# One transformer layer: four gated mixing branches, then a gated feed-forward

A Trainium2 kernel in Tile, and a series of changes to it. Each change is traced through the code, then its result is given.

The kernel normalises and transposes a 512 by 1024 input, keeps it as high and low `F32R` halves, and forms each large product in `mm3` from three matmuls per contraction step. `branches` traces a convolution, a recurrent, a differential-attention and a dilated-attention branch, and `gates` adds each one, scaled by a tanh gate, into `merged`; an output projection and the feed-forward follow. In the mixing phase PSUM is divided by tag: "g" with two slots for most of the large products, "s" with two, "o" with three and "u" with one for the branches' own work. Most weights rotate through two slots, and GPSIMD issues many of the DMAs, among them those that spill through DRAM tiles. Data waits and slot waits come from tracked accesses to tiles, while `place`, `behind` and `issue_after` only add issue-order edges that carry no wait.

## The inputs

The reference program's inputs, by name, type and shape:

~~~text
x: float32 [1, 512, 1024]
norm_mix_pre: float32 [1, 1024]
norm_mix_post: float32 [1, 1024]
norm_ffn_pre: float32 [1, 1024]
norm_ffn_post: float32 [1, 1024]
w_in: float32 [1, 1024, 8704]
gate_bias: float32 [1, 4096]
rwkv_mu: float32 [1, 1024]
rwkv_w0: float32 [1, 256]
rwkv_w_up: float32 [1, 64, 256]
rwkv_a0: float32 [1, 256]
rwkv_a_up: float32 [1, 64, 256]
rwkv_g_up: float32 [1, 128, 256]
rwkv_k_k: float32 [1, 256]
rwkv_k_a: float32 [1, 256]
rwkv_r_k: float32 [1, 4, 64]
rwkv_ln_g: float32 [1, 256]
rwkv_ln_b: float32 [1, 256]
diff_lam_q1: float32 [1, 32]
diff_lam_k1: float32 [1, 32]
diff_lam_q2: float32 [1, 32]
diff_lam_k2: float32 [1, 32]
diff_subln_g: float32 [1, 64]
conv_dw_w: float32 [1, 31, 1, 256]
conv_dw_b: float32 [1, 256]
conv_ln_g: float32 [1, 256]
conv_ln_b: float32 [1, 256]
w_branch: float32 [1, 4, 256, 1024]
w_out: float32 [1, 1024, 1024]
ffn_w_gate: float32 [1, 1024, 2816]
ffn_w_up: float32 [1, 1024, 2816]
ffn_w_down: float32 [1, 2816, 1024]
~~~

## The kernel

This version passes the check below. Parts that the changes do not touch are left out, as marked.

~~~python
import math
from contextlib import ExitStack, nullcontext
import numpy as np
import concourse.bass as bass
import concourse.tile as tile
from concourse import mybir
from concourse.masks import make_identity
F32 = mybir.dt.float32
F32R = mybir.dt.float32r
AF = mybir.ActivationFunctionType
ALU = mybir.AluOpType
AX = mybir.AxisListType
PSUM = bass.MemoryType.PSUM
DRAM = bass.MemoryType.DRAM
S, D, NT, KD = 512, 1024, 4, 8
RT = 6
WB = 2
WR = 2
PACE = (60, 20, 8, 16, 16)
HELD = ("out0_0", "out0_1", "fg0", "fu0", "fg1")
FN = (80, 90)
PLACE = (("diff_k0", 16), ("diff_k1", 23), ("gate07", 0), ("dil_k10", 23), ("dil_q12", 6), ("dil_q00", 22), ("gate21", 20))
FH = 3
PRI = 3000
DFF, NFF = 2816, 22
DECAY = 0.606531
BIG = 1e30
VEC = [("gate_bias", 32), ("mu", 8), ("w0", 2), ("a0", 2), ("k_k", 2), ("k_a", 2), ("r_k", 2),
# ... lines 29 to 33 left out
NVEC = _o
ROWS = [("mix_post", 1024), ("ffn_post", 1024),
# ... lines 36 to 40 left out
CONV_A, CONV_B = 4096, 4352
DIL_Q, DIL_K, DIL_V = 1024, 1792, 2560
DIFF_Q, DIFF_K, DIFF_V = 3328, 3584, 3840
GATE = 4608
PIECES = {}
_W = [0]
def _piece(name, width):
    PIECES[name] = (_W[0], width)
    _W[0] += 128 * width
CM = {}
TM = {}
def _cm(name, col):
    CM[name] = col
    _piece(name, 1024)
def _tm(name, col):
    for _i in range(2):
        TM[f"{name}_{_i}"] = (col, _i)
        _piece(f"{name}_{_i}", 1024)
# ... lines 59 to 85 left out
def kern(tc, A):
    nc = tc.nc
    W = A["wblk"]
    with ExitStack() as ctx:
        cp = ctx.enter_context(tc.tile_pool(name="const", bufs=1))
        wp = ctx.enter_context(tc.tile_pool(name="wts", bufs=2))
        hp_ = ctx.enter_context(tc.tile_pool(name="hT", bufs=1))
        ident = cp.tile([128, 128], F32, name="ident")
        make_identity(nc, ident)
        vec = cp.tile([128, NVEC], F32, name="vec")
        half_neg = cp.tile([128, 16], F32, name="half_neg")
        nc.vector.memset(half_neg, -0.5)
        def V(name, i):
            return vec[:, VOFF[name] + i:VOFF[name] + i + 1]
        def row_bc(pool, name, eng):
            w = dict(ROWS)[name]
            t = pool.tile([128, w], F32, name=f"row_{name}")
            eng.dma_start(out=t, in_=A["rows"][0:1, ROFF[name]:ROFF[name] + w].to_broadcast([128, w]))
            return t
        early, splits, first_split, held = {}, {}, {}, {}
        def wload(name, offset=None, own=None):
# ... lines 107 to 111 left out
            with tc.high_priority(offset=offset):
                raw = wp.tile([128, 1280], F32, tag="raw", name=f"wr_{name}", bufs=WR)
# ... lines 114 to 116 left out
                if own:
                    hi, lo = held[name] = tuple(own.tile([128, w], F32R, name=f"{p}_{name}") for p in ("wh", "wl"))
                else:
                    hi = wp.tile([128, 1280], F32R, tag="whi", name=f"wh_{name}", bufs=WB)
                    lo = wp.tile([128, 1280], F32R, tag="wlo", name=f"wl_{name}", bufs=WB)
# ... lines 122 to 128 left out
            return hi, lo
        def split_from(ps, hi, lo):
            with tc.high_priority(offset=PRI):
                nc.scalar.copy(out=hi, in_=ps)
                nc.vector.tensor_tensor(out=lo, in0=ps, in1=hi.bitcast(F32), op=ALU.subtract)
        def hold(again, *names):
            for n in names:
                if again:
                    early[n] = held.pop(n)
                else:
                    held[n] = wload(n)
        products, starts, later = [], {}, {}
        def behind(ins, product):
            tc.add_manual_dep(ins, product.name, mybir.DependencyInfo(mybir.DependencyClass.NoSync, mybir.DependencyReason.DATA), reason="order")
        def place(what, name, n):
            for ins in later[what] if isinstance(later[what], list) else [later[what]]:
                behind(ins, products[starts[name] + n])
        def mm3(ps, a, b, first, last):
            for i, j in ((0, 0), (0, 1), (1, 0)):
                ins = nc.tensor.matmul(out=ps, lhsT=a[i], rhs=b[j], start=first and i + j == 0, stop=last and i == 1)
                products.append(ins.ins)
        h_hi = hp_.tile([128, KD, S], F32R, name="h_hi", tag="h_hi")
        h_lo = hp_.tile([128, KD, S], F32R, name="h_lo", tag="h_lo")
        def cm_gemm(ps, name, hh=(h_hi, h_lo), halves=(slice(0, S),)):
            w = wload(name)
            starts.setdefault(name, len(products))
            for ts_ in halves:
                for k in range(KD):
                    c = slice(k * 128, k * 128 + 128)
                    mm3(ps[:, ts_], (w[0][:, c], w[1][:, c]), (hh[0][:, k, ts_], hh[1][:, k, ts_]), k == 0, k == KD - 1)
            return w
        HALF = (slice(0, 256), slice(256, 512))
        def tm_gemm(ps, name, hh=(h_hi, h_lo)):
            for i in range(2):
                w = wload(f"{name}_{i}")
                starts[f"{name}_{i}"] = len(products)
                for t in range(NT):
                    tt = slice(t * 128, (t + 1) * 128)
                    for kk in range(4):
                        k = i * 4 + kk
                        c = slice(kk * 256, (kk + 1) * 256)
                        mm3(ps[t // 2][:, t % 2, :], (hh[0][:, k, tt], hh[1][:, k, tt]), (w[0][:, c], w[1][:, c]),
                            k == 0 and t % 2 == 0, k == KD - 1 and t % 2 == 1)
        pows, scaled = [], []
        def rstd_of(pool, var, n, scale, eps, name):
            m = pool.tile([128, n], F32, name=f"{name}_m", tag=f"rs_m{n}", bufs=2)
            nc.vector.tensor_scalar(out=m, in0=var, scalar1=scale, scalar2=eps, op0=ALU.mult, op1=ALU.add)
            r = pool.tile([128, n], F32, name=f"{name}_r", tag=f"rs_r{n}", bufs=2)
            pows.append(nc.gpsimd.tensor_tensor(out=r, in0=m, in1=half_neg[:, :n], op=ALU.pow))
            return r
        def norm_rows(xt, ts_, pool, pref, nj):
            xn = []
            for t in ts_:
                junk = pool.tile([128, D], F32, name=f"{pref}j{t}", tag=f"n_j{t % nj}", bufs=1)
                ssq = pool.tile([128, 1], F32, name=f"{pref}s{t}", tag="n_s", bufs=4)
                nc.scalar.activation(out=junk, in_=xt(t), func=AF.Square, accum_out=ssq)
                r = rstd_of(pool, ssq, 1, 1.0 / D, 1e-6, f"{pref}{t}")
                scaled.append((nc.gpsimd if pref == "hn" and t > 1 else nc.vector).tensor_scalar(out=junk, in0=xt(t), scalar1=r, scalar2=0.0, op0=ALU.mult, op1=ALU.add).ins)
                xn.append(junk)
            return xn
        def norm_transpose(xn, hf, gain, ps, hh, pref, tags):
            tk = HALF[hf]
            trs = []
            for q in range(4):
                tag = tags[q % len(tags)]
                p = ps.tile([128, 2, 256], F32, name=f"{pref}p{hf}{q}", tag=tag[0], bufs=tag[1])
# ... lines 195 to 206 left out
        with ExitStack() as mx:
            mp = mx.enter_context(tc.tile_pool(name="mix", bufs=1, reuse_waits="tile"))
            with ExitStack() as bx:
                ps = bx.enter_context(tc.tile_pool(name="ps", bufs=1, space=PSUM))
                def gps(name):
                    return ps.tile([128, S], F32, name=name, tag="g", bufs=2)
                def sps(shape, name):
                    return ps.tile(shape, F32, name=name, tag="s", bufs=2)
                def ops(shape, name):
                    return ps.tile(shape, F32, name=name, tag="o", bufs=3)
                merged = hp_.tile([128, KD, S], F32, name="merged", tag="merged")
                def y_tiles(n):
                    return (mp.tile([128, 2, S], F32R, name=f"y_hi{n}", tag=f"y_hi{n in (0, 1)}"),
                            mp.tile([128, 2, S], F32R, name=f"y_lo{n}", tag=f"y_lo{n in (0, 1)}"))
                with tc.tile_pool(name="start", bufs=1) as sp:
                    with tc.high_priority():
                        xts = [sp.tile([128, D], F32, name=f"xt{t}") for t in range(NT)]
                        for t in range(2):
                            tc.keep_in_program_order(nc.sync.dma_start(out=xts[t], in_=A["x"][t * 128:(t + 1) * 128, :]))
                        tc.keep_in_program_order(nc.sync.dma_start(out=vec, in_=A["vec"]))
                    early["conv_b0"] = wload("conv_b0")
                    with tc.high_priority():
                        for t in range(2, NT):
                            tc.keep_in_program_order(nc.sync.dma_start(out=xts[t], in_=A["x"][t * 128:(t + 1) * 128, :]))
                        xn = norm_rows(lambda t: xts[t], range(NT), sp, "hn", 4)
                        behind(first_split["conv_b0"], scaled[1])
                        for hf in range(2):
                            if hf:
                                early["conv_a0"] = wload("conv_a0", PRI + 500)
                            norm_transpose(xn[2 * hf:2 * hf + 2], hf, "mix_pre", ps, (h_hi, h_lo), "hn", (("s", 2), ("o", 3)))
                def ups(shape, name):
                    return ps.tile(shape, F32, name=name, tag="u", bufs=1)
                after_norm = pows[-1].ins
                env = dict(hold=hold, pows=pows, behind=behind, place=place, later=later, after_norm=after_norm, products=products, wx=wx, splits=splits, ups=ups, nc=nc, tc=tc, A=A, vec=vec, HALF=HALF, ps=ps, gps=gps, sps=sps, ops=ops, cm_gemm=cm_gemm, tm_gemm=tm_gemm,
                           wload=wload, V=V, row_bc=row_bc, rstd_of=rstd_of, ident=ident, cp=cp, mp=mp, split_from=split_from,
                           y_tiles=y_tiles, half_neg=half_neg, mm3=mm3)
                first = [True]
                def gates(n, y, hold=()):
                    yh, yl = y
                    for d in range(KD):
                        if d < len(hold):
                            wload(hold[d], own=env["ew"])
                        g = gps(f"g{n}{d}")
                        w = cm_gemm(g, f"gate{n}{d}")
                        th = mp.tile([128, S], F32, name=f"th{n}{d}", tag="th", bufs=2)
                        with tc.high_priority(offset=PRI):
                            nc.scalar.activation(out=th, in_=g, func=AF.Tanh, bias=hb[:, n * 8 + d:n * 8 + d + 1], scale=0.5)
                        p = gps(f"p{n}{d}")
                        for kk in range(2):
                            c = slice((8 + kk) * 128, (9 + kk) * 128)
                            mm3(p, (w[0][:, c], w[1][:, c]), (yh[:, kk, :], yl[:, kk, :]), kk == 0, kk == 1)
                        with tc.high_priority(offset=PRI):
                            if first[0]:
                                nc.vector.scalar_tensor_tensor(out=merged[:, d, :], in0=th, scalar=1.0, in1=p, op0=ALU.add, op1=ALU.mult)
                            else:
                                nc.vector.scalar_tensor_tensor(out=th, in0=th, scalar=1.0, in1=p, op0=ALU.add, op1=ALU.mult)
                                nc.vector.tensor_tensor(out=merged[:, d, :], in0=merged[:, d, :], in1=th, op=ALU.add)
                    first[0] = False
                hb = cp.tile([128, 32], F32, name="hb")
                with tc.issue_after(after_norm):
                    nc.gpsimd.tensor_scalar(out=hb, in0=vec[:, 0:32], scalar1=0.5, scalar2=0.0, op0=ALU.mult, op1=ALU.add)
                branches(env, gates)
            mx.close()
            x1 = hp_.tile([128, NT, D], F32, name="x1", tag="merged")
            ps = ctx.enter_context(tc.tile_pool(name="ps2", bufs=1, space=PSUM, reuse_waits="tile"))
            with ExitStack() as ox:
                op = ox.enter_context(tc.tile_pool(name="outp", bufs=1, side="right", reuse_waits="tile"))
                gpost = row_bc(op, "mix_post", nc.gpsimd)
                ots = [op.tile([128, 2, D], F32, name=f"ot{hf}", tag="ot", bufs=1) for hf in range(2)]
                xrs = [op.tile([128, 2, D], F32, name=f"xr{hf}", tag="xr", bufs=1) for hf in range(2)]
                oss = op.tile([128, NT, 4], F32, name="oss")
                fnt, done = [], []
                mh = op.tile([128, KD, S], F32R, name="mh")
                ml = op.tile([128, KD, S], F32R, name="ml")
# ... lines 281 to 284 left out
                for hf in range(2):
                    xr, ot = xrs[hf], ots[hf]
                    nc.gpsimd.dma_start(out=xr, in_=A["x"][256 * hf:256 * hf + 256].rearrange("(t p) d -> p t d", p=128))
                    for j in range(4):
                        p = [ps.tile([128, 256], F32, name=f"wo{hf}{j}{tt}", tag="g", bufs=6) for tt in range(2)]
# ... lines 290 to 299 left out
                        with tc.high_priority(offset=PRI):
                            cj = slice(j * 256, (j + 1) * 256)
                            for tt in range(2):
                                t = 2 * hf + tt
                                nc.vector.tensor_tensor(out=ot[:, tt, cj], in0=p[tt], in1=gpost[:, cj], op=ALU.mult)
                                jk = op.tile([128, 256], F32, name=f"jk{j}{t}", tag="jk", bufs=2)
                                nc.scalar.activation(out=jk, in_=p[tt], func=AF.Square, accum_out=oss[:, t, j:j + 1])
                    with tc.high_priority(offset=PRI):
                        for t in (2 * hf, 2 * hf + 1):
                            s1 = op.tile([128, 1], F32, name=f"os1{t}", tag="os1", bufs=2)
# ... lines 310 to 314 left out
        with ExitStack() as fx:
            pool = lambda name: fx.enter_context(tc.tile_pool(name=name, bufs=1, reuse_waits="tile"))
            fp = pool("ffn")
            fh, fl = [None] * NFF, [None] * NFF
            def gate_up(f, ts_, name, own):
                n = ts_.stop - ts_.start
                if fh[f] is None:
                    fh[f] = own.tile([128, S], F32R, name=f"fh{f}")
                    fl[f] = own.tile([128, S], F32R, name=f"fl{f}")
                g = ps.tile([128, S], F32, name=f"fg{name}", tag="g", bufs=6)
                cm_gemm(g, f"fg{f}", halves=(ts_,))
                sg = fp.tile([128, S], F32, name=f"sg{name}", tag="sg", bufs=2)
                with tc.high_priority(offset=PRI):
                    nc.scalar.activation(out=sg[:, :n], in_=g[:, ts_], func=AF.Silu)
                u = ps.tile([128, S], F32, name=f"fu{name}", tag="g", bufs=6)
# ... lines 330 to 347 left out
            acc = [[ps.tile([128, 512], F32, name=f"dn{t}{q}", tag="g" if t else "t", bufs=6 if t else 2) for q in range(2)] for t in range(NT)]
            def down(f, w, t, qs=(0, 1)):
                tt = slice(t * 128, (t + 1) * 128)
                for q in qs:
                    c = slice(q * 512, q * 512 + 512)
                    mm3(acc[t][q], (fh[f][:, tt], fl[f][:, tt]), (w[0][:, c], w[1][:, c]), f == 0, f == NFF - 1)
# ... lines 354 to 358 left out
            for t in range(NT):
                ss = fp2.tile([128, 3], F32, name=f"fss{t}", tag="fss", bufs=4)
                yo = fp2.tile([128, D], F32, name=f"yo{t}", tag="yo", bufs=4)
                for q in range(2):
# ... lines 363 to 365 left out
                    jk = fp.tile([128, 512], F32, name=f"fjk{t}{q}", tag="sg", bufs=2)
# ... lines 367 to 369 left out
                r = fp2.tile([128, 1], F32, name=f"fo_r{t}", tag="fo_r", bufs=4)
# ... lines 371 to 379 left out
def y_split(E, y, m, z, half):
    nc = E["nc"]
    nc.scalar.activation(out=y[0][:, m, :], in_=z, func=AF.Copy, scale=half)
    nc.vector.scalar_tensor_tensor(out=y[1][:, m, :], in0=z, scalar=half, in1=y[0][:, m, :].bitcast(F32), op0=ALU.mult, op1=ALU.subtract)
def conv_gemm(E, pool):
    nc, gps = E["nc"], E["gps"]
    u = pool.tile([128, 2, 30 + S], F32, name="cv_u", tag="cv_u")
    nc.gpsimd.memset(u[:, :, 0:30], 0.0)
    for m in range(2):
        pb, pa = gps(f"cvb{m}"), gps(f"cva{m}")
        th = pool.tile([128, S], F32, name=f"cv_th{m}", tag="cv_t", bufs=2)
# ... lines 391 to 401 left out
def conv_chain(E, pool, u):
    nc, V = E["nc"], E["V"]
    wh = pool.tile([128, 62], F32, name="cv_w")
    nc.vector.tensor_scalar(out=wh, in0=E["vec"][:, VOFF["dw"]:VOFF["dw"] + 62], scalar1=0.5, scalar2=0.0, op0=ALU.mult, op1=ALU.add)
    acc = pool.tile([128, 2, S], F32, name="cv_acc")
# ... lines 407 to 414 left out
def conv_tail(E, pool, acc):
    nc, V, ident, sps = E["nc"], E["V"], E["ident"], E["sps"]
    mv = pool.tile([128, NT, 2], F32, name="cv_mv")
    yt = pool.tile([128, NT, 256], F32, name="cv_yt", tag="cv_u")
# ... lines 419 to 426 left out
    st = pool.tile([128, NT, 6], F32, name="cv_st")
# ... lines 428 to 434 left out
    hg = pool.tile([128, 4], F32, name="cv_hg")
    nc.vector.tensor_scalar(out=hg, in0=E["vec"][:, VOFF["cln_g"]:VOFF["cln_g"] + 4], scalar1=0.5, scalar2=0.0, op0=ALU.mult, op1=ALU.add)
    y = E["y_tiles"](3)
    for m in range(2):
# ... lines 439 to 442 left out
        z = pool.tile([128, S], F32, name=f"cv_z{m}", tag="cv_t", bufs=2)
# ... lines 444 to 448 left out
def spill(E, pool, p, name, dst):
    nc = E["nc"]
    parts = [pool.tile([128, S], F32R, name=f"{name}{i}", tag=f"spill{i}", bufs=2) for i in range(2)]
    E["split_from"](p, parts[0], parts[1])
    for i in range(2):
        nc.gpsimd.dma_start(out=dst[i], in_=parts[i])
def diff_gemm(E, pool):
    nc, gps = E["nc"], E["gps"]
    out = {}
    for nm in ("q", "k"):
        out[nm] = E["dram"].tile([2, 2, 128, S], F32R, name=f"df_d{nm}")
        for m in range(2):
            p = gps(f"df{nm}{m}")
            E["cm_gemm"](p, f"diff_{nm}{m}")
            spill(E, pool, p, f"df_{nm}{m}", out[nm][:, m])
    v = pool.tile([128, NT, 256], F32, name="df_v")
    p = [gps(f"dfv{q}").rearrange("p (a b) -> p a b", a=2) for q in range(2)]
    E["tm_gemm"](p, "diff_v")
    with E["tc"].high_priority(offset=PRI):
        for q in range(2):
# ... lines 469 to 472 left out
def diff_chain(E, pool, X):
    nc, tc, ident, sps, pps, ops = E["nc"], E["tc"], E["ident"], E["ops"], E["sps"], E["ups"]
    cs = float(np.float32(32.0 ** -0.5))
    with E["tc"].high_priority(offset=PRI), E["tc"].issue_after(E["after_norm"]):
        lam = E["row_bc"](pool, "lam", nc.gpsimd)
    ls = pool.tile([128, 2], F32, name="df_ls")
    lj = pool.tile([128, 32], F32, name="df_lj")
    for i in range(2):
        nc.vector.tensor_tensor_reduce(out=lj, in0=lam[:, i * 64:i * 64 + 32], in1=lam[:, i * 64 + 32:i * 64 + 64], scale=1.0, scalar=0.0,
                                       op0=ALU.mult, op1=ALU.add, accum_out=ls[:, i:i + 1])
    nc.scalar.activation(out=ls, in_=ls, func=AF.Exp)
    nlam = pool.tile([128, 1], F32, name="df_nl")
    nc.vector.tensor_tensor(out=nlam, in0=ls[:, 1:2], in1=ls[:, 0:1], op=ALU.subtract)
    nc.vector.tensor_scalar(out=nlam, in0=nlam, scalar1=1.0, scalar2=-(0.8 - 0.6 * math.exp(0.0)), op0=ALU.mult, op1=ALU.add)
    keep = X["pool"]
    sg = keep.tile([128, 1], F32, name="df_sg")
    nc.vector.tensor_scalar(out=sg, in0=E["V"]("subln", 0), scalar1=1.0 - (0.8 - 0.6 * math.exp(0.0)), scalar2=0.0, op0=ALU.mult, op1=ALU.add)
    y = E["y_tiles"](2)
    for hp in range(2):
        bias = pool.tile([128, 2, S], F32, name=f"df_b{hp}", tag="df_b")
        nc.gpsimd.dma_start(out=bias, in_=E["A"]["diffb"][:, 2 * hp:2 * hp + 2])
        st = {nm: pool.tile([96, 4, S], F32R, name=f"df_stack{nm}{hp}", tag=f"df_stack{nm}") for nm in "qk"}
        for nm, order in (("q", (0, 1, 0)), ("k", (0, 0, 1))):
            for r, i in enumerate(order):
                nc.gpsimd.dma_start(out=st[nm][32 * r:32 * r + 32], in_=X[nm][i, hp].rearrange("(c d) t -> d c t", d=32))
        o = ops([128, S], f"dfo{hp}")
        den = pool.tile([128, NT, 2, 2], F32, name=f"df_den{hp}", tag="df_den", bufs=2)
        for t in range(NT):
            n = 128 * (t + 1)
            tq = slice(t * 128, (t + 1) * 128)
            PT = []
            for i in range(2):
                h = 2 * hp + i
                P = []
                for m in range(2):
                    s = sps([128, S], f"dfs{t}{h}{m}")
                    w = max(n, 256)
                    mm = nc.tensor.matmul(out=s[:, :w], lhsT=st["q"][:, 2 * i + m, tq], rhs=st["k"][:, 2 * i + m, :w], start=True, stop=True)
                    if hp == 0 and t == 0:
                        E["later"].setdefault("dfs", []).append(mm.ins)
                    xx = pool.tile([128, S], F32, name=f"df_x{t}{h}{m}", tag="df_x", bufs=4)
                    nm = pool.tile([128, 1], F32, name=f"df_nm{t}{h}{m}", tag="df_nm", bufs=4)
                    nc.vector.tensor_tensor_reduce(out=xx[:, :n], in0=s[:, :n], in1=bias[:, i, S - n:], scale=-cs, scalar=BIG * 4,
                                                   op0=ALU.add, op1=ALU.min, accum_out=nm)
                    nc.scalar.activation(out=xx[:, :n], in_=xx[:, :n], func=AF.Exp, scale=-1.0, bias=nm, accum_out=den[:, t, i, m:m + 1])
                    P.append(xx)
                c = pool.tile([128, 1], F32, name=f"df_c{t}{h}", tag="df_c", bufs=2)
                nc.vector.reciprocal(out=c, in_=den[:, t, i, 1:2])
                nc.vector.scalar_tensor_tensor(out=c, in0=c, scalar=den[:, t, i, 0:1], in1=nlam, op0=ALU.mult, op1=ALU.mult)
                nc.vector.scalar_tensor_tensor(out=P[0][:, :n], in0=P[1][:, :n], scalar=c, in1=P[0][:, :n], op0=ALU.mult, op1=ALU.add)
                pt = pps([128, NT, 128], f"dfp{t}{h}")
                for j in range(t + 1):
                    nc.tensor.transpose(out=pt[:, j, :], in_=P[0][:, j * 128:(j + 1) * 128], identity=ident)
                pT = pool.tile([128, NT, 128], F32, name=f"df_pT{t}{h}", tag="df_pT", bufs=4)
                nc.scalar.copy(out=pT[:, :t + 1, :], in_=pt[:, :t + 1, :])
                PT.append(pT)
            for j in range(t + 1):
                for i in range(2):
                    h = 2 * hp + i
                    nc.tensor.matmul(out=o[i * 64:i * 64 + 64, tq], lhsT=X["v"][:, j, h * 64:(h + 1) * 64], rhs=PT[i][:, j, :],
                                     start=(j == 0), stop=(j == t))
        z = keep.tile([128, S], F32, name=f"df_z{hp}", tag="spill0", bufs=2)
# ... lines 535 to 538 left out
        oo = keep.tile([128, NT, 2, 64], F32, name=f"df_oo{hp}", tag="spill1", bufs=2)
        nc.vector.reciprocal(out=den[:, :, :, 0], in_=den[:, :, :, 0])
        nc.vector.tensor_tensor(out=oo, in0=p, in1=den[:, :, :, 0:1].to_broadcast([128, NT, 2, 64]), op=ALU.mult)
        sq = keep.tile([128, NT, 2, 64], F32, name=f"df_sq{hp}", tag="spill0", bufs=2)
        nc.scalar.activation(out=sq, in_=oo, func=AF.Square)
        ss = keep.tile([128, NT * 2], F32, name=f"df_ss{hp}", tag="df_ss", bufs=1)
        nc.vector.tensor_reduce(out=ss, in_=sq.rearrange("p a b c -> p (a b) c"), axis=AX.X, op=ALU.add)
# ... lines 546 to 549 left out
        for t in range(NT):
            tr = nc.tensor.transpose(out=p[:, t * 128:(t + 1) * 128], in_=oo[:, t].rearrange("p a b -> p (a b)"), identity=ident)
            E["later"].setdefault(f"dfy{hp}", tr.ins)
        nc.scalar.activation(out=z, in_=p, func=AF.Copy, scale=sg)
        E["split_from"](z, y[0][:, hp, :], y[1][:, hp, :])
    return y
def dil_v(E, pool):
    nc, gps = E["nc"], E["gps"]
    v = pool.tile([128, NT, 3, 256], F32, name="dl_v")
    for g in range(3):
        p = [gps(f"dlv{g}{q}").rearrange("p (a b) -> p a b", a=2) for q in range(2)]
        E["tm_gemm"](p, f"dil_v{g}")
        with E["tc"].high_priority(offset=PRI):
            for q in range(2):
                nc.scalar.copy(out=v[:, 2 * q:2 * q + 2, g, :], in_=p[q])
        if g:
            dv = E["dram"].tile([S, 256], F32, name=f"dl_dv{g}")
# ... lines 567 to 569 left out
DIL_PARTS = [("q0", 0, F32R), ("q1", 0, F32R), ("k0", 0, F32R), ("k1", 0, F32R),
             ("q", 1, F32), ("k", 1, F32), ("q", 2, F32), ("k", 2, F32)]
def dil_tiles(pool, hp):
    out = {(n, g): pool.tile([128, S], dt, name=f"dl_{n}{g}{hp}") for n, g, dt in DIL_PARTS}
    return out
def dil_product(E, hp, nm, g, out):
    p = E["gps"](f"dl{nm}{hp}{g}")
    E["cm_gemm"](p, f"dil_{nm}{hp}{g}")
    if g == 0:
        E["split_from"](p, out[(nm + "0", 0)], out[(nm + "1", 0)])
    else:
        with E["tc"].high_priority(offset=PRI):
            E["nc"].scalar.copy(out=out[(nm, g)].rearrange("p (r i) -> p r i", r=4), in_=p.rearrange("p (i r) -> p r i", r=4))
def dil_qk(E, pool, hp):
    out = dil_tiles(pool, hp)
    for g in range(3):
        for nm in ("q", "k"):
            dil_product(E, hp, nm, g, out)
    return out
def dil_bias(E, pool, hp):
    bias = pool.tile([128, 2, 512], F32, name=f"dl_b{hp}")
    with E["tc"].issue_after(E["pows"][-2].ins):
        E["nc"].gpsimd.dma_start(out=bias, in_=E["A"]["dilb"][:, 2 * hp:2 * hp + 2, :])
    return bias
def dil_chain(E, pool, hp, qk, bias, v, y):
    nc, ident, sps, pps, ops = E["nc"], E["ident"], E["ops"], E["sps"], E["ups"]
    num, st = [], []
    for kind in range(2):
        o = ops([128, S], f"dlo{hp}{kind}")
        stat = pool.tile([128, NT, 2, 2], F32, name=f"dl_st{hp}{kind}", tag=f"dl_st{kind}", bufs=2)
        for t in range(NT):
            tq = slice(t * 128, (t + 1) * 128)
            if kind == 0:
                t0 = max(t - 1, 0)
                n, tb = (256, 0) if t else (128, 128)
                blocks = [(0, j) for j in range(t0, t + 1)]
            else:
                n, tb = 256, 256
                blocks = [(1, t), (2, t)]
            PT = []
            for i in range(2):
                h = 2 * hp + i
                R = slice(i * 64, i * 64 + 64)
                X = pool.tile([128, 256], F32, name=f"dl_x{kind}{h}{t}", tag="dl_x", bufs=4)
                s = sps([128, 256], f"dls{kind}{h}{t}")
                if kind == 0:
                    kk = slice(t0 * 128, t0 * 128 + 256)
# ... lines 617 to 627 left out
                pT = pool.tile([128, 2, 128], F32, name=f"dl_pT{kind}{h}{t}", tag="dl_pT", bufs=4)
# ... lines 629 to 638 left out
        z = pool.tile([128, S], F32, name=f"dl_num{hp}{kind}", tag=f"dl_num{kind}", bufs=1)
# ... lines 640 to 645 left out
    dS = E["dram"].tile([S, 4], F32, name=f"dl_dS{hp}")
    nc.gpsimd.dma_start(out=dS.rearrange("(i r) s -> i r s", r=4), in_=st[1].rearrange("p r h s -> p r (h s)"))
    sB = pool.tile([128, NT, 2, 2], F32, name=f"dl_sB{hp}", tag="dl_sB", bufs=2)
    nc.gpsimd.dma_start(out=sB.rearrange("p t h s -> p t (h s)"), in_=dS.rearrange("(t p) s -> p t s", p=128))
    w = pool.tile([128, 2, NT, 2], F32, name=f"dl_w{hp}", tag="dl_w", bufs=2)
    d = pool.tile([128, 2, NT, 2], F32, name=f"dl_d{hp}", tag="dl_d", bufs=2)
# ... lines 652 to 660 left out
    rb = pool.tile([128, 2, NT, 2, 64], F32, name=f"dl_rb{hp}", tag="dl_rb", bufs=1)
# ... lines 662 to 671 left out
def rwkv_gemm(E, pool):
    nc, gps, V = E["nc"], E["gps"], E["V"]
    om = pool.tile([128, 8], F32, name="rw_om")
    nc.vector.tensor_scalar(out=om, in0=E["vec"][:, VOFF["mu"]:VOFF["mu"] + 8], scalar1=-1.0, scalar2=1.0, op0=ALU.mult, op1=ALU.add)
    X = {}
    tags = dict(z="rw_z", r="rw_r", k="rw_kv", v="rw_kv")
    for nm, c in (("z", 6), ("k", 2), ("r", 0), ("v", 4)):
        o = pool.tile([128, 2, S], F32, name=f"rw_{nm}", tag=tags[nm], bufs=2 if nm in "kv" else 1)
        for m in range(2):
            p = E["ops"]([128, S], f"rw{nm}{m}") if m else gps(f"rw{nm}{m}")
            E["cm_gemm"](p, f"rw_{nm}{m}")
            pm = pool.tile([128, S + 1], F32, name=f"rw_pm{nm}{m}", tag="rw_t", bufs=RT)
# ... lines 684 to 689 left out
def rwkv_chain(E, pool, X):
# ... lines 691 to 693 left out
    with tc.issue_after(E["after_norm"]):
        ups = pool.tile([128, 512], F32, name="rw_ups")
        nc.gpsimd.dma_start(out=ups, in_=A["rwup"])
        msk = pool.tile([128, 3, 128], F32, name="rw_msk")
        nc.gpsimd.dma_start(out=msk, in_=A["masks"])
        rst = pool.tile([128, S], F32, name="rw_rst", tag="rw_t", bufs=RT)
        nc.gpsimd.dma_start(out=rst, in_=A["reset"])
        sel = pool.tile([128, 2], F32, name="rw_sel")
        nc.gpsimd.dma_start(out=sel, in_=A["sel"])
    hv = pool.tile([128, 8], F32, name="rw_hv")
# ... lines 704 to 710 left out
    def tmp(name):
        return pool.tile([128, S], F32, name=name, tag="rw_t", bufs=RT)
    kr = pool.tile([128, 2, NT, 2, 128], F32, name="rw_kr")
    bW = pool.tile([128, 2, S], F32, name="rw_bW")
    kW = pool.tile([128, 2, S], F32, name="rw_kW")
    gT = pool.tile([128, 2, S], F32, name="rw_gT")
    G = pool.tile([128, 2, NT], F32, name="rw_G")
    vt = pool.tile([128, NT, 256], F32, name="rw_vt")
    sums = pool.tile([128, NT, 4], F32, name="rw_sums")
    pss = E["ups"]([128, 2, NT, 4], "rw_pss")
    def to_tokens(src, dst, m):
        p = ops([128, NT, 128], "rw_tt")
        for c in range(NT):
            nc.tensor.transpose(out=p[:, c, :], in_=src[:, c * 128:(c + 1) * 128], identity=ident)
        nc.scalar.copy(out=dst[:, :, m * 128:(m + 1) * 128], in_=p)
    def head_sums(i, m, src):
        for c in range(NT):
            mm = nc.tensor.matmul(out=pss[:, i, c, 2 * m:2 * m + 2], lhsT=src[:, c * 128:(c + 1) * 128], rhs=sel, start=True, stop=True)
            E["later"].setdefault(f"pss{i}{m}{c}", []).append(mm.ins)
    d2 = pool.tile([128, NT, 4], F32, name="rw_d2")
    nd2 = pool.tile([128, NT, 4], F32, name="rw_nd2")
# ... lines 732 to 738 left out
    for m in range(2):
# ... lines 740 to 757 left out
        L = tmp(f"rw_L{m}")
        nc.vector.tensor_tensor_scan(out=L, data0=rst, data1=lw, initial=0.0, op0=ALU.mult, op1=ALU.add)
        mid = pool.tile([128, NT], F32, name=f"rw_mid{m}", tag="rw_mid", bufs=2)
# ... lines 761 to 780 left out
    dT = dp.tile([64, 32, 32], F32, name="rw_dT")
    dK = dp.tile([64, 32, 32], F32, name="rw_dK")
    O = pool.tile([128, NT, 4, 128], F32, name="rw_O")
    for c in range(NT):
        T = O[:, c]
        p = [ops([128, 2, 128], f"rw_pA{c}{i}") for i in range(2)]
        for q in range(2):
            for i in range(2):
                R = slice(i * 64, i * 64 + 64)
# ... lines 790 to 802 left out
def rwkv_leaf(E, pool, st):
    nc, A, tc, dT, dK = E["nc"], E["A"], E["tc"], st["dT"], st["dK"]
    TL = pool.tile([128, 32, 32], F32, name="rw_TL", tag="rw_z")
    KLL = pool.tile([128, 2, 32, 16], F32, name="rw_KL", tag="rw_r")
    KL, lt = KLL[:, 0], KLL[:, 1]
    nc.gpsimd.dma_start(out=KL, in_=A["leaf"])
    for i in range(2):
        nc.gpsimd.dma_start(out=TL[64 * i:64 * i + 64], in_=dT)
    for j in range(31, 0, -1):
        cc, n = slice(j // 2, 16), 16 - j // 2
        with tc.issue_after(E["splits"]["gate30"]) if j == 31 else nullcontext():
            nc.vector.tensor_tensor(out=lt[:, 0:j, cc], in0=TL[:, 0:j, j:j + 1].to_broadcast([128, j, n]),
                                    in1=KL[:, j:j + 1, cc].to_broadcast([128, j, n]), op=ALU.mult)
        nc.vector.tensor_tensor(out=KL[:, 0:j, cc], in0=KL[:, 0:j, cc], in1=lt[:, 0:j, cc], op=ALU.subtract)
    for i in range(2):
        nc.gpsimd.dma_start(out=dK[:, :, 16 * i:16 * i + 16], in_=KL[64 * i:64 * i + 64])
def rwkv_out(E, pool, pool2, st, after):
# ... lines 820 to 824 left out
    for i, tag in enumerate(("rw_z", "rw_r")):
        K0 = pool.tile([128, 2, 4, 128], F32, name=f"rw_K0{i}", tag=tag)
# ... lines 827 to 831 left out
    Sm = [pool.tile([128, 128], F32, name=f"rw_S{m}") for m in range(2)]
    SG = [pool.tile([128, 128], F32, name=f"rw_SG{m}") for m in range(2)]
# ... lines 834 to 837 left out
    def w4(name, tag="rw_t", bufs=RT):
        return pool.tile([128, 4, 128], F32, name=name, tag=tag, bufs=bufs)
    def mm4(name, lhs, rhs, rows, cols):
        p = ops([128, 4, 128], name)[rows, :, cols]
        for h in range(4):
            nc.tensor.matmul(out=p[:, h, :], lhsT=lhs[:, h, :], rhs=rhs[:, h, :], start=True, stop=True)
        return p
    def to_channels(c, oc):
        cs = slice(c * 128, (c + 1) * 128)
        p = ops([128, 2, 128], f"rw_py{c}")
        for m in range(2):
            tr = nc.tensor.transpose(out=p[:, m, :], in_=oc[:, m * 128:(m + 1) * 128], identity=ident)
            E["later"].setdefault(f"py{c}", tr.ins)
        nc.vector.tensor_tensor(out=gT[:, :, cs], in0=p, in1=gT[:, :, cs], op=ALU.mult)
    oc = None
    for c in range(NT):
# ... lines 854 to 859 left out
        K = w4(f"rw_K{c}")
        nc.gpsimd.tensor_copy(out=K.rearrange("p a (b c i) -> p (a b) c i", c=16, i=2), in_=nat)
        ZT = w4(f"rw_ZT{c}")[:, :, lo3]
        zz = w4(f"rw_Z{c}")
        Z, ZZ = zz[:, :, lo2], zz[:, :, hi2]
# ... lines 865 to 869 left out
        BK = pool.tile([128, 4, 2, 128], F32, name=f"rw_BK{c}", tag="rw_kv", bufs=2)
        AR = w4(f"rw_AR{c}")
        p = [sps([128, 2, 256], f"rw_pB{c}{i}") for i in range(2)]
        for q in range(2):
            for i in range(2):
                R = slice(i * 64, i * 64 + 64)
# ... lines 876 to 886 left out
        for q in range(2):
            for i in range(2):
                R = slice(i * 64, i * 64 + 64)
# ... lines 890 to 892 left out
        if c < NT - 1:
            bk = pool.tile([128, 2, 256], F32, name=f"rw_bk{c}", tag="rw_bk", bufs=2)
# ... lines 895 to 907 left out
        X0 = pool.tile([128, 256], F32, name=f"rw_X0{c}", tag="rw_X0", bufs=2)
# ... lines 909 to 918 left out
        if c < NT - 1:
            pS = ops([128, 2, 64], f"rw_pS{c}")
            for h in range(4):
                hc = slice(h * 64, h * 64 + 64)
                R = slice((h % 2) * 64, (h % 2) * 64 + 64)
# ... lines 924 to 928 left out
        Wt = pool.tile([128, 256], F32, name=f"rw_W{c}", tag="rw_W", bufs=2)
        nc.vector.tensor_tensor(out=Wt.rearrange("p (h v) -> p h v", h=4), in0=p, in1=nd2[:, c].unsqueeze(2).to_broadcast([128, 4, 64]), op=ALU.mult)
        with after(PACE[4]):
            if c < NT - 1:
                for h in range(4):
                    hc = slice(h * 64, h * 64 + 64)
                    R = slice((h % 2) * 64, (h % 2) * 64 + 64)
# ... lines 936 to 939 left out
        if c < NT - 1:
            for m in range(2):
                if c:
                    nc.vector.tensor_scalar(out=SG[m], in0=Sm[m], scalar1=G[:, m, c:c + 1], scalar2=0.0, op0=ALU.mult, op1=ALU.add)
                for i in range(2):
                    R = slice(i * 64, i * 64 + 64)
# ... lines 946 to 950 left out
        st = pool.tile([128, 4, 6], F32, name=f"rw_st{c}", tag="rw_st", bufs=2)
        mv = pool.tile([128, 4, 2], F32, name=f"rw_mv{c}", tag="rw_mv", bufs=2)
# ... lines 953 to 956 left out
        oc = pool.tile([128, 256], F32, name=f"rw_oc{c}", tag="rw_oc", bufs=2)
# ... lines 958 to 969 left out
def branches(E, gates):
    tc, place = E["tc"], E["place"]
    pool = lambda name, side="left", **k: tc.tile_pool(name=name, bufs=1, side=side, reuse_waits="tile", **k)
    with ExitStack() as cx:
        E["dram"] = cx.enter_context(tc.tile_pool(name="dram", bufs=1, space=DRAM))
        dfx = cx.enter_context(pool("dfx", "right"))
        with pool("rw", "right") as rw:
            with pool("cv") as cv:
                u = conv_gemm(E, cv)
                X = rwkv_gemm(E, rw)
                st = rwkv_chain(E, rw, X)
                yc = conv_chain(E, cv, u)
                DX = diff_gemm(E, dfx)
                for c in range(NT):
                    for m in range(2):
                        place(f"pss0{m}{c}", f"diff_q{m}", 4 + 5 * c)
                for i in range(2):
                    place(f"cvp{i}", *PLACE[0])
                    place(f"cvq{i}", *PLACE[1])
                gates(3, yc)
                for c in range(NT):
                    place(f"pA{c}", "gate30", 3 + 5 * c)
                    for m in range(2):
                        place(f"pss1{m}{c}", "gate31", 2 + 6 * c + 3 * m)
                with tc.high_priority(offset=1000):
                    rwkv_leaf(E, rw, st)
            dlv = cx.enter_context(pool("dlv"))
            n = [len(E["products"])]
            v = dil_v(E, dlv)
            def after(k):
                n[0] += k
                return tc.issue_after(E["products"][min(n[0], len(E["products"])) - 1])
            with tc.high_priority(offset=1500), after(0):
                yr = rwkv_out(E, rw, dlv, st, after)
        dlq = cx.enter_context(pool("dlq", "right"))
        qk0 = dil_qk(E, dlq, 0)
        place("py3", *PLACE[5])
        with pool("dfc") as df:
            yd = diff_chain(E, df, DX)
            gates(0, yr)
            place("dfs", "gate00", 8)
        bias = [dil_bias(E, dlq, hp) for hp in range(2)]
        dl = cx.enter_context(pool("dlc"))
        yl = E["y_tiles"](1)
        dil_chain(E, dl, 0, qk0, bias[0], v, yl)
        qk1 = dil_qk(E, cx.enter_context(pool("dlq1")), 1)
        dil_chain(E, dl, 1, qk1, bias[1], v, yl)
    E["ew"] = E["wx"].enter_context(pool("ew", "right"))
    gates(2, yd)
    place("dfy0", *PLACE[2])
    place("dfy1", *PLACE[3])
    for i in range(2):
        place(f"dlw0{i}", *PLACE[4])
        place(f"dlw1{i}", *PLACE[6])
    gates(1, yl, HELD)
def consts():
# ... lines 1026 to 1028 left out
    rel = p + 384 - c
    cs = np.float32(32.0 ** -0.5)
    sl = (2.0 ** (-8.0 * np.arange(1, 5) / 4)).astype(np.float32)
    tb = np.zeros((128, 4, 512), np.float32)
    for h in range(4):
        b = (-sl[h] * rel.astype(np.float32)).astype(np.float64) / np.float64(cs)
        tb[:, h] = np.where(rel >= 0, b, -BIG * 8)
    out["diffb"] = tb
    sl = (2.0 ** (-8.0 * np.arange(1, 13) / 12)).astype(np.float32).reshape(3, 4)
# ... lines 1038 to 1040 left out
        def put(cols, rel, ok, g):
            b = -sl[g, h] * rel.astype(np.float32)
            tb[:, h, cols] = np.where(ok, b * np.float32(8), np.float32(-BIG * 8))
# ... lines 1044 to 1064 left out
def layout(inp):
    I = {k: np.asarray(v) for k, v in inp.items()}
    arr = {}
    W = np.empty(_W[0], np.float32)
    win = I["w_in"][0]
    def put(name, a):
        off, w = PIECES[name]
        W[off:off + 128 * w] = a.reshape(-1)
    def cols(w, c, n=128):
        return w[:, c:c + n].reshape(-1, 128, n).transpose(1, 0, 2)
# ... lines 1075 to 1090 left out
    def cv(a):
        return a.reshape(-1, 128).T
    parts = dict(gate_bias=cv(I["gate_bias"]), mu=cv(I["rwkv_mu"]), w0=cv(I["rwkv_w0"]), a0=cv(I["rwkv_a0"]), k_k=cv(I["rwkv_k_k"]),
                 k_a=cv(I["rwkv_k_a"]), r_k=cv(I["rwkv_r_k"]), mix_pre=cv(I["norm_mix_pre"]), ffn_pre=cv(I["norm_ffn_pre"]), dw_b=cv(I["conv_dw_b"]), cln_g=cv(I["conv_ln_g"]), cln_b=cv(I["conv_ln_b"]),
                 subln=np.tile(I["diff_subln_g"], (1, 2)).T,
# ... lines 1096 to 1104 left out
def kernel(**inputs):
# ... lines 1106 to 1110 left out
    for name, a in data.items():
        arrays[f"in_{name}_dram"] = a
        A[name] = nc.dram_tensor(f"in_{name}_dram", a.shape, mybir.dt.from_np(a.dtype), kind="ExternalInput").ap()
    A["out"] = nc.dram_tensor("out_0_dram", (S, D), F32, kind="ExternalOutput").ap()
# ... lines 1115 to 1119 left out
~~~

## The check

Each version is built for the chip and then run in the instruction-level simulator with its race detector on. The run must end, and the outputs must be finite and agree with the reference within bounds. A version can fail by a data race (a PSUM bank conflict among them), a semaphore race, a deadlock, NaN or inf, wrong values, a read of memory that it has not written, or a refusal by the build. The simulator fills memory that was never written with NaN and refuses most reads of bytes that still belong to an earlier tile. Tile gives a tile its slot at its first write; tiles of one tag take their slots in the order in which the code first writes them, while other ready work may be reordered; a deadlock over slots is found when the kernel is built.

## Change 1, to the kernel above

~~~diff
--- before.py
+++ after.py
@@ -987,10 +987,6 @@
                     place(f"cvp{i}", *PLACE[0])
                     place(f"cvq{i}", *PLACE[1])
                 gates(3, yc)
-                for c in range(NT):
-                    place(f"pA{c}", "gate30", 3 + 5 * c)
-                    for m in range(2):
-                        place(f"pss1{m}{c}", "gate31", 2 + 6 * c + 3 * m)
                 with tc.high_priority(offset=1000):
                     rwkv_leaf(E, rw, st)
             dlv = cx.enter_context(pool("dlv"))
~~~

The change removes the loop in `branches` that placed the `pA{c}` matmuls and the `pss1{m}{c}` head sums behind chosen products of `gate30` and `gate31`. Two things are to be checked: whether every read of `rw_pss` and the `rw_pA` tiles is still ordered after its matmuls by tracked dependencies alone, and whether the slots of tags "o" and "u" can still be granted in code order without a deadlock.

`head_sums` writes `pss[:, i, c, 2 * m:2 * m + 2]`, two columns per matmul, each with `start=True, stop=True`. Two values of `i`, two of `m` and four chunks give 16 disjoint pieces in one bank. The Trainium skill's PSUM page says that an opening matmul clears the bank's written-bits and leaves its data, so these one-matmul groups keep their sums in any order. The twelve deleted `place` calls end in `behind`, whose edge is `DependencyClass.NoSync`: an issue order without a wait. A reader of `rw_pss` or `rw_pA` gets its wait from the tile's tracked accesses, which the diff does not touch.

Tag "o" has `bufs=3` and tag "u" has `bufs=1`. `rwkv_chain` asks for `rw_pss` on "u" and for eight `rw_pA` tiles, two per chunk, on "o"; `diff_chain` asks for `dfo0` on "u" later. First writes keep this code order. The edges to `gate30` and `gate31` only leave the ordering graph, and taking arcs out of a graph without a circle cannot close one.

Verdict: it passes the check.

Result: the version passed the check.

## Change 2, to the kernel above

~~~diff
--- before.py
+++ after.py
@@ -475,6 +475,7 @@
     cs = float(np.float32(32.0 ** -0.5))
     with E["tc"].high_priority(offset=PRI), E["tc"].issue_after(E["after_norm"]):
         lam = E["row_bc"](pool, "lam", nc.gpsimd)
+    bias = pool.tile([128, 4, S], F32, name="df_b")
     ls = pool.tile([128, 2], F32, name="df_ls")
     lj = pool.tile([128, 32], F32, name="df_lj")
     for i in range(2):
@@ -487,14 +488,16 @@
     keep = X["pool"]
     sg = keep.tile([128, 1], F32, name="df_sg")
     nc.vector.tensor_scalar(out=sg, in0=E["V"]("subln", 0), scalar1=1.0 - (0.8 - 0.6 * math.exp(0.0)), scalar2=0.0, op0=ALU.mult, op1=ALU.add)
+    st = {nm: pool.tile([96, 8, S], F32R, name=f"df_stack{nm}") for nm in "qk"}
+    def fetch(hp):
+        hs = slice(2 * hp, 2 * hp + 2)
+        nc.gpsimd.dma_start(out=bias[:, hs], in_=E["A"]["diffb"][:, hs])
+        for nm, order in (("q", (0, 1, 0)), ("k", (0, 0, 1))):
+            for r, i in enumerate(order):
+                nc.gpsimd.dma_start(out=st[nm][32 * r:32 * r + 32, 4 * hp:4 * hp + 4], in_=X[nm][i, hp].rearrange("(c d) t -> d c t", d=32))
+    fetch(0)
     y = E["y_tiles"](2)
     for hp in range(2):
-        bias = pool.tile([128, 2, S], F32, name=f"df_b{hp}", tag="df_b")
-        nc.gpsimd.dma_start(out=bias, in_=E["A"]["diffb"][:, 2 * hp:2 * hp + 2])
-        st = {nm: pool.tile([96, 4, S], F32R, name=f"df_stack{nm}{hp}", tag=f"df_stack{nm}") for nm in "qk"}
-        for nm, order in (("q", (0, 1, 0)), ("k", (0, 0, 1))):
-            for r, i in enumerate(order):
-                nc.gpsimd.dma_start(out=st[nm][32 * r:32 * r + 32], in_=X[nm][i, hp].rearrange("(c d) t -> d c t", d=32))
         o = ops([128, S], f"dfo{hp}")
         den = pool.tile([128, NT, 2, 2], F32, name=f"df_den{hp}", tag="df_den", bufs=2)
         for t in range(NT):
@@ -507,12 +510,12 @@
                 for m in range(2):
                     s = sps([128, S], f"dfs{t}{h}{m}")
                     w = max(n, 256)
-                    mm = nc.tensor.matmul(out=s[:, :w], lhsT=st["q"][:, 2 * i + m, tq], rhs=st["k"][:, 2 * i + m, :w], start=True, stop=True)
+                    mm = nc.tensor.matmul(out=s[:, :w], lhsT=st["q"][:, 2 * h + m, tq], rhs=st["k"][:, 2 * h + m, :w], start=True, stop=True)
                     if hp == 0 and t == 0:
                         E["later"].setdefault("dfs", []).append(mm.ins)
                     xx = pool.tile([128, S], F32, name=f"df_x{t}{h}{m}", tag="df_x", bufs=4)
                     nm = pool.tile([128, 1], F32, name=f"df_nm{t}{h}{m}", tag="df_nm", bufs=4)
-                    nc.vector.tensor_tensor_reduce(out=xx[:, :n], in0=s[:, :n], in1=bias[:, i, S - n:], scale=-cs, scalar=BIG * 4,
+                    nc.vector.tensor_tensor_reduce(out=xx[:, :n], in0=s[:, :n], in1=bias[:, h, S - n:], scale=-cs, scalar=BIG * 4,
                                                    op0=ALU.add, op1=ALU.min, accum_out=nm)
                     nc.scalar.activation(out=xx[:, :n], in_=xx[:, :n], func=AF.Exp, scale=-1.0, bias=nm, accum_out=den[:, t, i, m:m + 1])
                     P.append(xx)
@@ -531,6 +534,11 @@
                     h = 2 * hp + i
                     nc.tensor.matmul(out=o[i * 64:i * 64 + 64, tq], lhsT=X["v"][:, j, h * 64:(h + 1) * 64], rhs=PT[i][:, j, :],
                                      start=(j == 0), stop=(j == t))
+            if hp == 0 and t == 0:
+                seen = pool.tile([128, 1], F32, name="df_seen")
+                cp = nc.gpsimd.tensor_copy(out=seen, in_=den[:, t, 1, 1:2])
+                with tc.issue_after(cp.ins):
+                    fetch(1)
         z = keep.tile([128, S], F32, name=f"df_z{hp}", tag="spill0", bufs=2)
         nc.scalar.copy(out=z, in_=o)
         p = pps([128, NT, 2, 64], f"dfr{hp}")
~~~

The change makes `bias` and `st` hold both head pairs and loads them through `fetch`, the second pair behind a GPSIMD copy of `den` into `df_seen`. Two things are to be checked: whether each `2 * h + m` and `h` index reads the half that `fetch` filled for that pair, and whether the GPSIMD copy and the DMAs behind it can issue without a circular wait.

`fetch(hp)` writes `bias[:, 2 * hp:2 * hp + 2]` and `st[nm][32 * r:32 * r + 32, 4 * hp:4 * hp + 4]`, four slices of 32 rows for each of three row groups. With `h = 2 * hp + i`, the index `2 * h + m` equals `4 * hp + 2 * i + m`: 0 to 3 for the first pair, 4 to 7 for the second. The bias index `h` is 0, 1 and then 2, 3. Both calls are traced before the `hp == 1` matmuls, so each read finds its own half and waits for the DMAs that fill it.

The copy reads `den[:, 0, 1, 1:2]`, written by the `Exp` of `i = 1`, `m = 1`. That `Exp` needs a score from `fetch(0)`, and the four `df_x` tiles of this `t` fit `bufs=4`. The placement of the scores behind `gate00` leads to a product on tag "g", which `diff_chain` does not use. `issue_after(cp.ins)` then queues `fetch(1)` behind the copy. Its destinations are in tiles whose slots `fetch(0)` already took, and nothing before the copy reads slices 4 to 7, so the chain never turns back.

Verdict: it passes the check.

Result: the version passed the check.

## Change 3, on top of change 1

~~~diff
--- before.py
+++ after.py
@@ -237,7 +237,7 @@
                 def ups(shape, name):
                     return ps.tile(shape, F32, name=name, tag="u", bufs=1)
                 after_norm = pows[-1].ins
-                env = dict(hold=hold, pows=pows, behind=behind, place=place, later=later, after_norm=after_norm, products=products, wx=wx, splits=splits, ups=ups, nc=nc, tc=tc, A=A, vec=vec, HALF=HALF, ps=ps, gps=gps, sps=sps, ops=ops, cm_gemm=cm_gemm, tm_gemm=tm_gemm,
+                env = dict(hold=hold, behind=behind, place=place, later=later, after_norm=after_norm, products=products, wx=wx, splits=splits, ups=ups, nc=nc, tc=tc, A=A, vec=vec, HALF=HALF, ps=ps, gps=gps, sps=sps, ops=ops, cm_gemm=cm_gemm, tm_gemm=tm_gemm,
                            wload=wload, V=V, row_bc=row_bc, rstd_of=rstd_of, ident=ident, cp=cp, mp=mp, split_from=split_from,
                            y_tiles=y_tiles, half_neg=half_neg, mm3=mm3)
                 first = [True]
@@ -475,6 +475,7 @@
     cs = float(np.float32(32.0 ** -0.5))
     with E["tc"].high_priority(offset=PRI), E["tc"].issue_after(E["after_norm"]):
         lam = E["row_bc"](pool, "lam", nc.gpsimd)
+    bias = pool.tile([128, 4, S], F32, name="df_b")
     ls = pool.tile([128, 2], F32, name="df_ls")
     lj = pool.tile([128, 32], F32, name="df_lj")
     for i in range(2):
@@ -487,14 +488,16 @@
     keep = X["pool"]
     sg = keep.tile([128, 1], F32, name="df_sg")
     nc.vector.tensor_scalar(out=sg, in0=E["V"]("subln", 0), scalar1=1.0 - (0.8 - 0.6 * math.exp(0.0)), scalar2=0.0, op0=ALU.mult, op1=ALU.add)
+    st = {nm: pool.tile([96, 8, S], F32R, name=f"df_stack{nm}") for nm in "qk"}
+    for hp in range(2):
+        with tc.issue_after(E["splits"]["dil_k02"]) if hp else nullcontext():
+            hs = slice(2 * hp, 2 * hp + 2)
+            for nm, order in (("q", (0, 1, 0)), ("k", (0, 0, 1))):
+                for r, i in enumerate(order):
+                    nc.gpsimd.dma_start(out=st[nm][32 * r:32 * r + 32, 4 * hp:4 * hp + 4], in_=X[nm][i, hp].rearrange("(c d) t -> d c t", d=32))
+            nc.gpsimd.dma_start(out=bias[:, hs], in_=E["A"]["diffb"][:, hs])
     y = E["y_tiles"](2)
     for hp in range(2):
-        bias = pool.tile([128, 2, S], F32, name=f"df_b{hp}", tag="df_b")
-        nc.gpsimd.dma_start(out=bias, in_=E["A"]["diffb"][:, 2 * hp:2 * hp + 2])
-        st = {nm: pool.tile([96, 4, S], F32R, name=f"df_stack{nm}{hp}", tag=f"df_stack{nm}") for nm in "qk"}
-        for nm, order in (("q", (0, 1, 0)), ("k", (0, 0, 1))):
-            for r, i in enumerate(order):
-                nc.gpsimd.dma_start(out=st[nm][32 * r:32 * r + 32], in_=X[nm][i, hp].rearrange("(c d) t -> d c t", d=32))
         o = ops([128, S], f"dfo{hp}")
         den = pool.tile([128, NT, 2, 2], F32, name=f"df_den{hp}", tag="df_den", bufs=2)
         for t in range(NT):
@@ -588,7 +591,7 @@
     return out
 def dil_bias(E, pool, hp):
     bias = pool.tile([128, 2, 512], F32, name=f"dl_b{hp}")
-    with E["tc"].issue_after(E["pows"][-2].ins):
+    with E["tc"].issue_after(E["splits"]["gate02"]):
         E["nc"].gpsimd.dma_start(out=bias, in_=E["A"]["dilb"][:, 2 * hp:2 * hp + 2, :])
     return bias
 def dil_chain(E, pool, hp, qk, bias, v, y):
@@ -983,6 +986,8 @@
                 for c in range(NT):
                     for m in range(2):
                         place(f"pss0{m}{c}", f"diff_q{m}", 4 + 5 * c)
+                        place(f"pss1{m}{c}", "diff_v_1", 2 + 6 * (2 * c + m))
+                    place(f"pA{c}", "diff_v_1", 4 + 11 * c)
                 for i in range(2):
                     place(f"cvp{i}", *PLACE[0])
                     place(f"cvq{i}", *PLACE[1])
@@ -1003,7 +1008,6 @@
         with pool("dfc") as df:
             yd = diff_chain(E, df, DX)
             gates(0, yr)
-            place("dfs", "gate00", 8)
         bias = [dil_bias(E, dlq, hp) for hp in range(2)]
         dl = cx.enter_context(pool("dlc"))
         yl = E["y_tiles"](1)
~~~

The change loads both head pairs into wider `bias` and `st` tiles, wraps DMAs in `issue_after` on `splits` entries, places `pA` and `pss1` behind `diff_v_1`, and drops the `dfs` placement and `pows` from `env`. Two things are to be checked: whether the `diff_v_1` edges form no cycle with slot waits, and whether every `E` and `splits` key still read exists at its use.

`tm_gemm` records `starts["diff_v_1"]` before 4 × 4 × 3 = 48 products. The new indices reach 2 + 6 × 7 = 44 and 4 + 33 = 37. Those products write tag "g" from `h_hi`, `h_lo` and weights, none of it made by `pss1` or `pA`, so these edges lead back to nothing.

`dil_qk(E, dlq, 0)` loads `dil_k02` before `diff_chain`, and `gates(0, yr)` loads `gate02` before `dil_bias`, whose read of `E["pows"]` is replaced. The keys are there.

The fault is in the two readers. The new loop fills `st[nm][:, 4:8]` and `bias[:, 2:4]` for `hp == 1`, yet the matmul still uses `2 * i + m`, which is 0 to 3 for either `hp`, and the reduce still uses `bias[:, i, S - n:]`. In the second pass heads 2 and 3 therefore get the scores of heads 0 and 1, with slopes 2^-2 and 2^-4 where 2^-6 and 2^-8 belong. `X["v"]` is indexed by the true `h`. All these bytes were written and finite, but the attention of half the heads is wrong and reaches the output through `y` and `gates(2, yd)`.

Verdict: it gives wrong values.

Result: the version gave wrong values.

~~~text
output 0 (1, 512, 1024): relative error 7.469e-01 (under 2e-2 is asked for); farthest at (0, 322, 278): 4.521826267242432 for -22.190078735351562
~~~

## Change 4, on top of change 2

~~~diff
--- before.py
+++ after.py
@@ -596,7 +596,7 @@
     return out
 def dil_bias(E, pool, hp):
     bias = pool.tile([128, 2, 512], F32, name=f"dl_b{hp}")
-    with E["tc"].issue_after(E["pows"][-2].ins):
+    with E["tc"].issue_after(E["splits"]["gate02"]):
         E["nc"].gpsimd.dma_start(out=bias, in_=E["A"]["dilb"][:, 2 * hp:2 * hp + 2, :])
     return bias
 def dil_chain(E, pool, hp, qk, bias, v, y):
@@ -995,10 +995,6 @@
                     place(f"cvp{i}", *PLACE[0])
                     place(f"cvq{i}", *PLACE[1])
                 gates(3, yc)
-                for c in range(NT):
-                    place(f"pA{c}", "gate30", 3 + 5 * c)
-                    for m in range(2):
-                        place(f"pss1{m}{c}", "gate31", 2 + 6 * c + 3 * m)
                 with tc.high_priority(offset=1000):
                     rwkv_leaf(E, rw, st)
             dlv = cx.enter_context(pool("dlv"))
~~~

The change passes the split of `gate02` instead of a norm's `pow` to the `issue_after` around the `dil_bias` DMAs, and removes the placement of `pA` and `pss1` behind gate products. Two things are to be checked: whether `splits["gate02"]` exists when `dil_bias` runs and its use in `issue_after` closes no cycle, and whether the `rw_pss` and `rw_pA` matmuls stay ordered by their data and slots alone.

`gates(0, yr)` calls `cm_gemm(g, "gate02")`, hence `wload("gate02")`, and stands before the `dil_bias` calls; `rwkv_leaf` reads `E["splits"]["gate30"]` under the same kind of key after `gates(3, yc)`. The entry exists. The weight tiles have `WB = 2`, so the split of `gate02` can wait for the release of `gate00`, last read by the products with `yr`. `rwkv_out` and these products are all traced earlier. The `dl_b` tile is first read in `dil_chain`, traced later. Any edge from its DMA to the split therefore runs one way.

The removed placements were `NoSync` edges without waits. `head_sums` issues single matmuls with `start=True, stop=True` on disjoint two-column pieces of one bank. By the Trainium skill's PSUM page, a group's start clears bits and keeps data, so their order does not change the sums. `rw_pss` holds the one slot of "u", and the `rw_pA` pairs pass through the three of "o" in code order. Readers wait by tracked access to these tiles, and dropped arcs close no circle.

Verdict: it passes the check.

Result: the version passed the check.
